# A change to a kernel

A Trainium2 kernel in raw Bass. Each change is traced through the code before it is run; then its result is given, and at the end why.

## The inputs

From the reference program:

~~~python
D_MODEL = 1024
BATCH = 1
SEQ = 256
DEPTH = 2
HEAD_DIM = 64
NSA_HEADS = 6
NSA_KV_GROUPS = 2
NSA_REP = NSA_HEADS // NSA_KV_GROUPS
N_BRANCH = 3
CMP_LEN = 32
CMP_STRIDE = 16
CMP_HIDDEN = 2 * HEAD_DIM
SEL_BLOCK = 64
SEL_TOP_N = 16
WINDOW = 512
NSA_Q_BLOCK = 32
MLA_HEADS = 5
MLA_Q_RANK = 256
MLA_KV_RANK = 128
MLA_NOPE_DIM = 64
MLA_ROPE_DIM = 32
MLA_V_DIM = 64
ATTN_Q_BLOCK = 128
RET_HEADS = 5
RET_CHUNK = 128
ROPE_THETA = 500000.0
PARTIAL_ROPE_DIM = HEAD_DIM // 4
RET_THETA = 10000.0
D_FF = 4 * D_MODEL
NORM_EPS = 1e-6
NEG_INF = -1e30
FORCE_SCORE = 1e9
NSA_Q_W = NSA_HEADS * HEAD_DIM
NSA_KV_W = NSA_KV_GROUPS * HEAD_DIM
NSA_GATE_W = NSA_HEADS * N_BRANCH
MLA_OUT_W = MLA_HEADS * MLA_V_DIM
RET_W = RET_HEADS * HEAD_DIM
MIX_WIDTH = NSA_Q_W + MLA_OUT_W + RET_W
IN_SIZES = (NSA_Q_W, NSA_KV_W, NSA_KV_W, NSA_KV_W, NSA_KV_W, NSA_KV_W, NSA_KV_W, NSA_GATE_W,
            MLA_Q_RANK, MLA_KV_RANK, MLA_ROPE_DIM, RET_W, RET_W, RET_W, RET_W)
CTX_LEN = 256
def setup_inputs(seed=0):
    out = dict(first_inputs(seed))
    for name, value in second_inputs(seed + 1).items():
        if name != "x":
            out[name + "_2"] = value
    return out
def setup_inputs(seed=0):
    import zlib
    import numpy as np
    out = dict(_drawn_inputs(seed))
    spreads = {}
    factors = {'ln1_gain': 2.784,
     'cmp_pos_k': 8.0,
     'mla_q_norm': 8.0,
     'mla_kv_norm': 8.0,
     'ret_gn_gain': 6.633,
     'final_gain': 2.807,
     'ctx_2': 3.464,
     'ab_b_ada_2': 8.0,
     'ab_norm_g_2': 8.0,
     'ab_conv_b_2': 8.0,
     'ab_ln_g_2': 8.0,
     'ab_ln_b_2': 8.0,
     'ab_q_norm_g_2': 8.0,
     'ab_k_norm_g_2': 8.0,
     'cd_b_ada_2': 8.0,
     'cd_norm_g_2': 7.008,
     'cd_rpb_2': 8.0}
    for name, (base, spread) in spreads.items():
        noise = np.random.default_rng([zlib.crc32(name.encode()), seed]).standard_normal(out[name].shape)
        drawn = base * np.exp(spread * noise) if base else spread * noise
        out[name] = __import__('jax').numpy.asarray(drawn.astype(out[name].dtype))
    for name, factor in factors.items():
        out[name] = (out[name] * factor).astype(out[name].dtype)
    return out
~~~

## The kernel

This version passes the check below. Parts that the changes do not touch are left out, as marked.

~~~python
from contextlib import ExitStack, contextmanager
import numpy as np
import concourse.bass as bass
from concourse import mybir
F32 = mybir.dt.float32
F32R = mybir.dt.float32r
I32 = mybir.dt.int32
ALU = mybir.AluOpType
ACT = mybir.ActivationFunctionType
AX = mybir.AxisListType
P = 128
D = 1024
KC = D // P
SEQ = 256
TT = SEQ // P
# ... lines 16 to 21 left out
SLAB = 4096
HALF = SLAB // 2
SLOTS = 5
PART = SLAB // 4
PARTS = 3
ROW_RSTD = 56
AHEAD = 2
BANK = 512
# ... lines 30 to 36 left out
N_IN = 2866
W_IN_SLABS = -(-N_IN // BANK)
NSA_PAIRS = ((0, 3), (1, 4), (2, 5))
# ... lines 40 to 42 left out
ROPE_N = 56
AB_VAL0, AB_GATE0, AB_Q0, AB_K0, AB_V0, AB_Z0, AB_N = 0, 512, 1024, 1536, 1664, 1792, 2816
# ... lines 45 to 51 stand in the diff
OFF_DIAGONAL = GRID_W - 1 - N_DC // 2
LAYER_SLABS = [("w_in", W_IN_SLABS), ("cmp_k", 1), ("cmp_v", 1), ("small", 1), ("adapt0", 1), ("adapt1", 2),
               ("adapt3", 3), ("w_out", 2), ("ffn", 16)]
ADA_NAMES = ("ab_ada", "cd_ada")
ADA_SLABS = 3 * D // BANK
# ... lines 57 to 62 stand in the diff
SECOND_SLABS = [("ab_in", 6), ("ab_out", 2), ("cd_in", 6), ("cd_out", 2)]
SMALL_W = 2 * 480 + 640 + 2 * HD
UQ0, UKV0, W2K0, W2V0 = 0, 960, 1600, 1664
class InOrder:
    def __init__(self, engine, done):
        self.engine, self.done, self.n = engine, done, 0
    def __call__(self, instruction):
        self.n += 1
        instruction.then_inc(self.done, 1)
        self.engine.wait_ge(self.done, self.n)
def slab_plan():
    halves, first, first_part, n_parts = [], {}, {}, 0
    uses = [((name, layer), name, layer * n, n) for layer in range(DEPTH) for name, n in LAYER_SLABS]
    uses += [(name, name, 0, n) for name, n in SECOND_SLABS]
    for key, name, at, n in uses:
# ... lines 78 to 86 left out
        for i in range(n):
            for c0 in (0, HALF):
# ... lines 89 to 94 stand in the diff
def build_program(nc, dram, out):
    plan, first, first_part = slab_plan()
    with ExitStack() as ctx:
        def sbuf(name, shape, dt=F32):
            return ctx.enter_context(nc.sbuf_tensor(name, shape, dt))
        ring = sbuf("ring", [P, SLOTS, HALF])
        w_hi, w_lo = sbuf("w_hi", [P, PARTS, PART], F32R), sbuf("w_lo", [P, PARTS, PART], F32R)
        x = sbuf("x", [P, 4, D])
        mixed = sbuf("mixed", [P, 4, D])
# ... lines 104 to 117 left out
        rpb_rows = sbuf("rpb_rows", [D_HEADS * N_DR, 2 * GRID_W])
        gates = nc.dram_tensor("gates", (D,), F32, kind="Internal").ap()
        skew = nc.dram_tensor("skew", (D_HEADS, N_DR, 2 * GRID_W * GRID_W), F32, kind="Internal").ap()
        banks = ctx.enter_context(nc.psum_tensor("banks", [P, 8, BANK], F32))
        half_landed = [ctx.enter_context(nc.semaphore(f"half_landed{i}")) for i in range(SLOTS)]
# ... lines 123 to 125 left out
        part_used = ctx.enter_context(nc.semaphore("part_used"))
        x_here, tables_here, loaded = (ctx.enter_context(nc.semaphore(n)) for n in ("x_here", "tables_here", "loaded"))
        stored = ctx.enter_context(nc.semaphore("stored"))
        skew_here = ctx.enter_context(nc.semaphore("skew_here"))
        padded = ctx.enter_context(nc.semaphore("padded"))
        n_loaded, n_stages = [0], [0]
        def load_half(sp, i):
            if i >= len(plan):
                return
# ... lines 135 to 147 stand in the diff
            n = first_part[key] + q
            if q % 2 == 0:
# ... lines 150 to 152 left out
            nc.scalar.copy(w_hi[:, n % PARTS, :], part_source(key, q)).then_inc(hi_ready, 1)
# ... lines 154 to 162 left out
        for layer in range(DEPTH):
# ... lines 164 to 176 left out
        def multiply(dst, left, right, first_one, last_one, shares_bank=False):
            pairs = ((left[0], right[0]), (left[0], right[1]), (left[1], right[0]))
            for i, (a, b) in enumerate(pairs):
                mm = nc.tensor.matmul(dst, a, b, start=first_one and i == 0, stop=last_one and i == 2,
                                      skip_group_check=shares_bank)
            return mm
        def adapt_products(pe, layer, s, bank, signal=True):
# ... lines 184 to 202 left out
        def keep_busy(bank, n):
            for _ in range(n):
                nc.tensor.matmul(banks[:, bank, 0:P], ident[:], ident[:], start=True, stop=True)
        def advance(work, n=1000):
            for _ in range(n):
                next(work, None)
# ... lines 209 to 212 left out
        def stage(*names):
            n_stages[0] += 1
            sems = [nc.alloc_semaphore(f"{n}_{n_stages[0]}") for n in names]
            yield sems
            nc.clear_and_free_semaphores(sems)
            nc.all_engine_barrier()
# ... lines 219 to 223 left out
        NORM_SIGNALS = ("squares_summed", "norm_step", "norm_rstd", "scaled", "scaled_too", "x_turned", "norm_high",
                        "norm_whole", "norm_low")
        def norm_programs(signals, hidden, tiles, scales, shifts=None, spare=None, load_rest=None, power=None):
# ... lines 227 to 326 left out
            def before_pair(pe, q):
                low_here(pe, 2 * q + 2)
                if shared == 1 and q < 2:
                    turn(4 + 2 * q)
# ... lines 331 to 337 stand in the diff
                    norm["before_pair"](pe, q)
# ... lines 339 to 350 stand in the diff
        def multiply_features(pe, key, s, hidden, tokens, here=None):
            hi, lo = hidden
            for q in range(4):
# ... lines 354 to 356 left out
                wh, wl = part(key, 4 * s + q)
                for kk in range(2):
                    k = 2 * q + kk
                    for f in range(4):
                        cols = slice(f * P, (f + 1) * P)
                        left = (wh[:, kk, cols], wl[:, kk, cols])
                        right = (hi[:, k, 0:tokens], lo[:, k, 0:tokens])
                        if tokens == BANK:
                            mm = multiply(banks[:, 4 * (s % 2) + f, :], left, right, k == 0, k == KC - 1)
                        else:
# ... lines 367 to 372 stand in the diff
            with stage("turned", "copied0", "copied1", "tables_here") as (
                    turned, copied0, copied1, tables_here), nc.Block() as block:
                @block.sync
                def _(sp):
                    for dst, name in loads:
                        sp.dma_start(dst[:], dram[name]).then_inc(tables_here, 16)
# ... lines 379 to 407 left out
        def copy_out(engine, dst, src, scale=None, bias=None):
# ... lines 409 to 415 left out
        def project_features(key, hidden, fgT, qT, kT, v_rows, silu_z, fourier_y, tables, load_bias, mask_bias, norm_of,
# ... lines 417 to 424 left out
            with stage("evacuated", "bias_here", "tables_here", "gates_here", "tanh_ready", "channels_ready",
# ... lines 426 to 432 left out
                    nc.sbuf_tensor("cd_whole", [P, 2, SEQ], F32) as spare, \
# ... lines 434 to 547 left out
                def _(dve):
# ... lines 549 to 593 left out
                    for b in range(C_GROUPS // 2):
                        dve.wait_ge(product_ready, 2 * b + 2)
                        dve.wait_ge(evacuated, Z + 2)
                        nc.vector.scalar_tensor_tensor(
                            out=fourier_y[:, 2 * b:2 * b + 2, :].rearrange("p f s -> p (f s)"), in0=banks[:, 6 + b, :],
# ... lines 599 to 605 stand in the diff
                @block.tensor
                def _(pe):
                    if conditions:
# ... lines 609 to 615 stand in the diff
                    else:
                        keep_busy(6, 3)
# ... lines 618 to 623 left out
                def _(dve):
                    def add_products(s):
                        cols = slice(s * BANK, (s + 1) * BANK)
                        products_done(dve, key, s)
                        if gates is not None:
                            for t in tiles:
                                nc.vector.tensor_tensor(mixed[:, t, cols], banks[:, 4 * s + t, :],
                                                        gates[t // 2][:, cols], ALU.mult).then_inc(gated, 1)
                        for i, t in enumerate(tiles):
                            src = banks[:, 4 * s + t, :]
                            if gates is not None:
                                dve.wait_ge(gated, s * len(tiles) + i + 1)
                                src = mixed[:, t, cols]
                            nc.vector.tensor_tensor(x[:, t, cols], src, x[:, t, cols], ALU.add)
                    for q in range(8):
                        split_own(split_lo, dve, key, q)
                        if conditions and q == 2:
                            add_biases(dve, 1, 7, turned, ada_ready)
                            find_scales(dve, ada_ready)
# ... lines 643 to 649 stand in the diff
            S, T, O = 0, 4, 6
            TURN, VALUES, WEIGH = 2, 4, 5
            SUMS = 6
            with stage("scores_ready", "max_ready", "probs_ready", "probs_turned",
# ... lines 654 to 697 left out
                def _(dve):
# ... lines 699 to 703 left out
                    def step_both(i, w):
# ... lines 705 to 710 left out
                        if done is not None:
                            R = len(done["rows"])
# ... lines 713 to 749 left out
                def _(act):
# ... lines 751 to 762 left out
                    def copy_turned(i):
# ... lines 764 to 767 left out
                        nc.scalar.copy(probsT[:, i % 2, 0:w], banks[:, T + i % 2, 0:w]).then_inc(turned_copied, 1)
# ... lines 769 to 773 left out
        def attend_turned(units, buffers, finish_vector, finish_scalar):
            probs, probsT, nmax, total, inverse = buffers
# ... lines 776 to 782 stand in the diff
                    scores_ready, max_ready, probs_ready, scaled, probs_turned, turned_copied,
                    values_ready, dve_step, y_ready, high_ready), nc.Block() as block:
                @block.tensor
                def _(pe):
# ... lines 787 to 820 left out
                    scores(0)
# ... lines 822 to 827 stand in the diff
                            values(i - VALUES)
                    keep_busy(0, 6)
                @block.vector
                def _(dve):
# ... lines 832 to 842 left out
                    def row_max(i, src, r):
# ... lines 844 to 848 left out
                        if m < n:
                            so_far = nmax[:, i % SUMS, r + 1:r + 2]
                            dve.wait_ge(dve_step, note(nc.vector.tensor_reduce(so_far, src[:, c0 + m:c0 + n], AX.X,
                                                                               ALU.min)))
                        here = src[:, c0:c0 + m]
                        return nc.vector.tensor_tensor_reduce(here, here, mask, 1.0, so_far, ALU.add, ALU.min, least)
                    def invert(w):
                        dve.wait_ge(probs_ready, w + 1)
                        here = inverse[:, w % 3, 0:len(units[w]["rows"])]
                        return note(nc.vector.reciprocal(here, total[:, w % SUMS, 0:len(units[w]["rows"])]))
                    def scale(w):
                        for r, (_, _, c0, n, _, _, _) in enumerate(units[w]["rows"]):
# ... lines 861 to 867 stand in the diff
                        if i < n_units:
# ... lines 869 to 874 left out
                def _(act):
                    def exponential(i):
# ... lines 877 to 881 left out
                        src = banks[:, S + i % 4, :]
# ... lines 883 to 887 left out
                    def copy_turned(i):
                        act.wait_ge(probs_turned, i + 1)
                        if i >= TURNED:
# ... lines 891 to 897 stand in the diff
                            copy_turned(i - TURN)
                        finish_scalar(act, i, y_ready, high_ready)
        def rope(dve, step, v, cos, sin, half, temps):
            advance(rope_steps(dve, step, v, cos, sin, half, temps))
        def rope_steps(dve, step, v, cos, sin, half, temps):
            T, H = v.shape[1], v.shape[2]
# ... lines 904 to 917 left out
        def first_block():
            with ExitStack() as local:
                def sb(name, shape, dt=F32):
                    return local.enter_context(nc.sbuf_tensor(name, shape, dt))
# ... lines 922 to 952 left out
                            def copy(engine, bank, dst=dst, h0=h0, hs=hs, n=n, scale=scale):
                                return copy_out(engine, dst[:, h0:h0 + len(hs), :],
                                                bank[0:MLA_QK, 0:n].rearrange("p (h s) -> p h s", h=len(hs)),
                                                scale)
# ... lines 957 to 1056 left out
        def scope(layer):
            with ExitStack() as local:
                yield lambda name, shape, dt=F32: local.enter_context(nc.sbuf_tensor(f"{name}_{layer}", shape, dt))
        def causal_unit(qT, kT, vs, causal, weigh, gates=None):
# ... lines 1061 to 1063 left out
        def add_weigh(column):
            def weigh(t, product, inverse):
                here = mixed[:, t, column:column + HD]
# ... lines 1067 to 1073 left out
        def project_and_prepare(layer, hidden, widths, proj, four, cosT, sinT, gn_gain, branch, find_angles,
                                angles, norm_of, load_rest):
# ... lines 1076 to 1084 stand in the diff
                    norm["sync"](sp)
                    sp.dma_start(gn_gain[:], dram["gn_gain"][layer:layer + 1, :].broadcast_to([P, RET_H * HD])
# ... lines 1087 to 1089 left out
                    sp.wait_ge(loaded, n_loaded[0])
                    if layer == 0:
# ... lines 1092 to 1116 stand in the diff
                        last.then_inc(evacuated, 1)
                    for q in range(4 * n_slabs):
                        split_own(split_hi, act, key, q)
                        if layer == 0 and q == 10:
                            act.wait_ge(angles_ready, 1)
                            nc.scalar.activation(sinT[:], angles[0], ACT.Sin)
                            nc.scalar.activation(cosT[:], angles[1], ACT.Sin).then_inc(angles_turned, 1)
                            nc.scalar.activation(cond_t[:], cond, ACT.Tanh, scale=0.5).then_inc(cond_tanh, 1)
                        if q >= 5 and q % 4 == 1:
                            copy_products(q // 4 - 1)
                        if q == 14:
                            act.wait_ge(evacuated, GATE0 // BANK + 1)
# ... lines 1129 to 1204 left out
                def copy(engine, bank):
                    src = bank[g * HD:(g + 1) * HD, kv * SEQ:(kv + 1) * SEQ].rearrange("p (m e) -> p m e", e=2)
                    return copy_out(engine, k2[parity * HD:(parity + 1) * HD, kv, g, :], src[:, :, parity])
# ... lines 1208 to 1419 left out
        def retain(layer, proj, fT, decay, gn_gain, four):
            heads = [(fT[0:HD, 3, :], fT[0:HD, 5, :]), (fT[HD:P, 3, :], fT[HD:P, 5, :]),
# ... lines 1422 to 1426 left out
            with stage("scores_ready", "faded_ready", "values_ready", "dve_step", "sums_ready", "rstd_ready",
                       "pool_step", "turned", "ada_ready") as (
                    scores_ready, faded_ready, values_ready, dve_step, sums_ready, rstd_ready, pool_step, turned,
# ... lines 1430 to 1435 stand in the diff
                    if layer == 0:
                        for s, bank in ((3, 7), (4, 0), (5, 1)):
# ... lines 1438 to 1494 left out
        def turn_mixed(turned_y, T):
# ... lines 1496 to 1498 left out
            with stage("turned", "high_ready") as (turned, high_ready), nc.Block() as block:
# ... lines 1500 to 1510 left out
                def _(act):
                    for g in range(n_groups):
                        act.wait_ge(turned, g + 1)
                        nc.scalar.copy(hi[:, g * per:(g + 1) * per, 0:T * P],
                                       banks[:, g, :].rearrange("p (k s) -> p k s", k=per)).then_inc(high_ready, 1)
                @block.vector
                def _(dve):
                    for g in range(n_groups):
                        dve.wait_ge(high_ready, g + 1)
# ... lines 1520 to 1522 left out
        def feed_forward(layer, sb2, hidden, norm_of):
            hi, lo = hidden
            key = ("ffn", layer)
            relu, square = sb2("relu", [P, 4, SEQ]), sb2("square", [P, 4, SEQ])
# ... lines 1527 to 1534 stand in the diff
                    if layer == DEPTH - 1:
                        load_const(sp, x[:, TT:2 * TT, :], dram["ctx"])
# ... lines 1537 to 1542 left out
                def _(pe):
# ... lines 1544 to 1559 left out
                    def down(i, g):
                        pe.wait_ge(u_ready, g + 1)
                        for q in range(4):
                            pe.wait_ge(part_ready, first_part[key] + 4 * i + q + 1)
                            wh, wl = [w.rearrange("p k n -> p (k n)") for w in part(key, 4 * i + q)]
                            for t in range(TT):
                                tok = slice(t * P, (t + 1) * P)
                                for n in range(2):
                                    cols = slice(n * BANK, (n + 1) * BANK)
                                    mm = multiply(banks[:, 4 + 2 * t + n, :],
# ... lines 1570 to 1575 stand in the diff
                        (up if name == "w_up" else down)(i, g)
                    keep_busy(0, 8)
                @block.scalar
                def _(act):
                    norm["scalar"](act)
                    def activate(i, g):
                        products_done(act, key, i)
                        if g >= 1:
                            act.wait_ge(square_ready, g)
                        nc.scalar.activation(relu[:], hidden_banks(g), ACT.Relu).then_inc(relu_ready, 1)
                        act.wait_ge(square_ready, g + 1)
# ... lines 1587 to 1595 left out
                def _(dve):
                    norm["vector"](dve)
                    def activate(g):
                        dve.wait_ge(relu_ready, g + 1)
                        nc.vector.tensor_tensor(square[:], relu[:], relu[:], ALU.mult).then_inc(square_ready, 1)
                        dve.wait_ge(high_ready, g + 1)
                        nc.vector.tensor_tensor(u_lo[:, g % 2, :, :], square[:], u_hi[:, g % 2, :, :].bitcast(F32),
                                                ALU.subtract).then_inc(u_ready, 1)
                    for i in range(2 * FFN_GROUPS):
                        for q in range(PARTS):
                            split_own(split_lo, dve, key, 4 * i + q)
                        if i >= 1 and FFN_ORDER[i - 1][0] == "w_up":
# ... lines 1608 to 1617 stand in the diff
                                                           op0=ALU.mult, op1=ALU.add)
        def final_norm(gain_dram, store):
# ... lines 1620 to 1654 left out
        def second_block():
            with ExitStack() as local:
                def sb(name, shape, dt=F32):
                    return local.enter_context(nc.sbuf_tensor(name, shape, dt))
# ... lines 1659 to 1704 left out
                with scope("cd") as sb2:
# ... lines 1706 to 1740 left out
                    for k in range(D_HEADS // 2):
                        for t in own:
                            for h in (2 * k, 2 * k + 1):
                                lanes = slice(h % 2 * HD, (h % 2 + 1) * HD)
                                vs = [v_rows[:, t2, h * HD:(h + 1) * HD] for t2 in range(4)]
                                units.append({"rows": [(qT[lanes, k, t * P:(t + 1) * P], kT[lanes, k, :], 0, BANK, vs,
                                                        bias[:, t * D_HEADS + h, :],
# ... lines 1748 to 1773 stand in the diff
                        attend_turned(units, (sb3("probs", [P, 4, BANK]), sb3("probsT", [P, 4, BANK])) + sums2,
                                      finish_vector, finish_scalar)
                    out_project("cd_out", turned_y, own, [gate_rows[:, 0, :]])
        def turn_conditions(pe, half, bank, turned):
# ... lines 1778 to 1780 left out
            mm.then_inc(turned, 1)
        def add_biases(dve, half, bank, turned, ada_ready):
            dve.wait_ge(turned, 1)
# ... lines 1784 to 1802 left out
        def copy_gates(act, n_gates, rows_ready):
            for v in range(n_gates):
                act.wait_ge(rows_ready, v + 1)
# ... lines 1806 to 1817 stand in the diff
                else:
                    ins = dve.scalar_tensor_tensor(out=convolved(c), in0=tap, scalar=conv_w[:, c, j:j + 1],
                                                   in1=convolved(c), op0=ALU.mult, op1=ALU.add)
                ins.then_inc(done, 1)
# ... lines 1822 to 1824 left out
        def project_and_convolve(key, hidden, proj, uT, conv_w, conv_b, head_gains, axial,
                                 norm_of):
# ... lines 1827 to 1836 stand in the diff
                    evacuated, tanh_ready, glu_ready, glu_turned, uT_ready, zeroed, tap_done,
                    weights_here, tables_here, sums_ready, pool_step, *signals), \
                    nc.sbuf_tensor("ab_whole", [P, 2, 2 * SEQ], F32) as spare, nc.Block() as block:
                norm = norm_programs(signals, hidden, *norm_of, spare=spare)
                squares = spare[:, 0, 0:HD]
                @block.sync
                def _(sp):
                    sp.dma_start(conv_w[:], dram["conv_w"]).then_inc(weights_here, 16)
                    sp.dma_start(head_gains[:], dram["rows"][:, 2 * BANK:2 * BANK + 2 * HD].broadcast_to([P, 2 * HD])
                                 ).then_inc(tables_here, 16)
                    sp.dma_start(axial[:], dram["axial"]).then_inc(tables_here, 16)
# ... lines 1848 to 1850 left out
                def _(pool):
# ... lines 1852 to 1854 left out
                    pool.wait_ge(sums_ready, 4 * H)
                    step(nc.gpsimd.tensor_scalar(rstd[:, 0:4 * H], sums[:, 0:4 * H], 1.0 / HD, EPS, ALU.mult, ALU.add))
                    step(nc.gpsimd.tensor_tensor(rstd[:, 0:4 * H], rstd[:, 0:4 * H], minus_half[:, 0:4 * H], ALU.pow))
                    q = rstd[:, 0:4 * H].rearrange("p (t h) -> p t h", t=4)[:, :, 0:B_HEADS]
# ... lines 1859 to 1913 stand in the diff
                def _(dve):
                    norm["vector"](dve)
# ... lines 1916 to 1931 stand in the diff
            H = B_HEADS + B_KV
            qk = proj[:, :, AB_Q0:AB_Q0 + H * HD].rearrange("p t (h d) -> p t h d", h=H)
# ... lines 1934 to 2057 left out
    cols = [c for pair in NSA_PAIRS for h in pair for c in range(h * HD, (h + 1) * HD)]
# ... lines 2059 to 2098 left out
    cols = list(range(AB_Q0))
# ... lines 2100 to 2109 left out
    tiles = lambda v: np.ascontiguousarray(np.asarray(v).reshape(-1, P, D).transpose(1, 0, 2))
# ... lines 2111 to 2129 left out
    order, split = _ab_order()
    d["ab_in"] = _slabs(np.asarray(a["ab_w_in_2"])[:, :, order])
    for to, of in (("ab_ada", "ab_w_ada_2"), ("ab_out", "ab_w_out_2"), ("cd_ada", "cd_w_ada_2"),
                   ("cd_in", "cd_w_in_2"), ("cd_out", "cd_w_out_2")):
# ... lines 2134 to 2149 left out
    arrays, dram = {}, {}
    for name, a in _layout(inputs).items():
        arrays[f"in_{name}"] = a
        dram[name] = nc.dram_tensor(f"in_{name}", a.shape, mybir.dt.from_np(a.dtype), kind="ExternalInput").ap()
# ... lines 2154 to 2157 left out
~~~

## The check

Each version is built for the chip and then run in the instruction-level simulator with its race detector on. The run must end, and the outputs must be finite and agree with the reference within bounds. A version can fail by a data race, a semaphore race, a deadlock, NaN or inf, wrong values, a read of memory that it has not written, or a refusal by the build. The simulator fills memory that was never written with NaN and refuses most reads of bytes that still belong to an earlier tile.

## Change 1, to the kernel above

~~~diff
--- before.py
+++ after.py
@@ -45,7 +45,7 @@
 B_HEADS, B_KV = 8, 2
 CONV_W, CONV_PAD = 31, 15
 CONV_TILES = 4
-TAPS_WITH_SLABS = 74
+TAPS_WITH_SLABS = 78
 CD_F0, CD_Q0, CD_K0, CD_V0, CD_Z0, CD_N = 0, 512, 1024, 1536, 2048, 3072
 D_HEADS, C_GROUPS = 8, 4
 GRID_W, ROWS, N_DR, N_DC = 64, 4, 7, 31
@@ -57,6 +57,7 @@
 ADA_HALVES = {"adapt0": (0, 2), "adapt1": (2, 6), "adapt3": (6, 12)}
 WHOLE = ("cmp_k", "cmp_v", "small")
 COL_GROUPS, GROUP_COLS = 4, 32
+GLU, GLU_COLS = "ab_glu", BANK // 2
 FFN_GROUPS = DFF // BANK
 FFN_ORDER = [("w_up", 0)] + [u for g in range(1, FFN_GROUPS) for u in (("w_up", g), ("w_down", g - 1))]
 FFN_ORDER.append(("w_down", FFN_GROUPS - 1))
@@ -89,6 +90,8 @@
                 if name == "ffn":
                     name_of, g = FFN_ORDER[i]
                     halves.append((name_of, at // 2 + g, c0, HALF))
+                elif name == "ab_in" and i < 2:
+                    halves.append((GLU, i, c0, HALF))
                 else:
                     halves.append((name, at + i, c0, HALF))
     return halves, first, first_part
@@ -135,13 +138,21 @@
             if i >= SLOTS:
                 sp.wait_ge(half_used, i - SLOTS + 1)
             name, at, c0, width = plan[i]
+            if name == GLU:
+                for of in range(2):
+                    cols = slice(of * GLU_COLS, (of + 1) * GLU_COLS)
+                    sp.dma_start(ring[:, i % SLOTS, :].rearrange("p (k n) -> p k n", n=BANK)[:, :, cols],
+                                 dram["ab_in"][of, :, c0:c0 + HALF].rearrange("p (k n) -> p k n", n=BANK)[
+                                     :, :, at * GLU_COLS:(at + 1) * GLU_COLS]).then_inc(half_landed[i % SLOTS], 16)
+                return
             sp.dma_start(ring[:, i % SLOTS, 0:width], dram[name][at, :, c0:c0 + width]).then_inc(
                 half_landed[i % SLOTS], 16)
         def load_behind(sp, key, n_slabs, halves=2):
             for i in range(first[key], first[key] + halves * n_slabs):
                 load_half(sp, i + SLOTS)
         def half_here(engine, i):
-            engine.wait_ge(half_landed[i % SLOTS], 16 * (i // SLOTS + 1))
+            n_transfers = sum(2 if plan[j][0] == GLU else 1 for j in range(i % SLOTS, i + 1, SLOTS))
+            engine.wait_ge(half_landed[i % SLOTS], 16 * n_transfers)
         def part_source(key, q):
             return ring[:, (first[key] + q // 2) % SLOTS, (q % 2) * PART:(q % 2 + 1) * PART]
         def split_hi(act, key, q):
@@ -331,7 +342,7 @@
                     turn(5 + 2 * q)
             return {"sync": loads, "vector": on_vector, "gpsimd": on_gpsimd, "scalar": on_scalar,
                     "tensor": on_tensor, "before_pair": before_pair, "rstd": norm_rstd}
-        def multiply_slab(pe, key, s, hidden, width, tiles, norm=None, behind=None):
+        def multiply_slab(pe, key, s, hidden, width, tiles, norm=None, behind=None, tile_done=None):
             hi, lo = hidden
             for q in range(4):
                 if norm is not None and s == 0:
@@ -339,12 +350,15 @@
                 n = first_part[key] + 4 * s + q
                 pe.wait_ge(part_ready, n + 1)
                 wh, wl = part(key, 4 * s + q)
-                for kk in range(2):
+                by_tile = tile_done is not None and q == 3
+                for kk, t in ([(kk, t) for t in tiles for kk in range(2)] if by_tile else
+                              [(kk, t) for kk in range(2) for t in tiles]):
                     k = 2 * q + kk
-                    for t in tiles:
-                        cols = slice(t * P, (t + 1) * P)
-                        mm = multiply(banks[:, 4 * (s % 2) + t, 0:width], (hi[:, k, cols], lo[:, k, cols]),
-                                      (wh[:, kk, 0:width], wl[:, kk, 0:width]), k == 0, k == KC - 1)
+                    cols = slice(t * P, (t + 1) * P)
+                    mm = multiply(banks[:, 4 * (s % 2) + t, 0:width], (hi[:, k, cols], lo[:, k, cols]),
+                                  (wh[:, kk, 0:width], wl[:, kk, 0:width]), k == 0, k == KC - 1)
+                    if by_tile and kk == 1 and t != tiles[-1]:
+                        mm.then_inc(tile_done, 1)
                 mm.then_inc(part_used, 1)
                 if behind is not None:
                     behind(q)
@@ -367,6 +381,11 @@
                             mm = multiply(banks[:, 4 * (s % 2) + f // 2, (f % 2) * SEQ:(f % 2 + 1) * SEQ], left, right,
                                           k == 0 and f % 2 == 0, k == KC - 1, shares_bank=True)
                 mm.then_inc(part_used, 1)
+        def tile_here(engine, key, s, i, tiles, tile_done):
+            if i < len(tiles) - 1:
+                engine.wait_ge(tile_done, i + 1)
+            else:
+                products_done(engine, key, s)
         def products_done(engine, key, s):
             engine.wait_ge(part_used, first_part[key] + 4 * (s + 1))
         def transpose_groups(groups, busy, loads=()):
@@ -599,7 +618,8 @@
                             scalar=0.5, in1=silu_z[:, 2 * b:2 * b + 2, :].rearrange("p f s -> p (f s)"),
                             op0=ALU.mult, op1=ALU.mult)
         def out_project(key, turned_y, tiles, gates=None, conditions=False):
-            with stage("gated", "turned", "ada_ready") as (gated, turned, ada_ready), nc.Block() as block:
+            with stage("gated", "turned", "ada_ready", "tile_done") as (gated, turned, ada_ready, tile_done), \
+                    nc.Block() as block:
                 @block.sync
                 def _(sp):
                     load_behind(sp, key, 2)
@@ -609,7 +629,7 @@
                         turn_conditions(pe, 1, 7, turned)
                     keep_busy(6, 4 if conditions else 7)
                     for s in range(2):
-                        multiply_slab(pe, key, s, turned_y, BANK, tiles)
+                        multiply_slab(pe, key, s, turned_y, BANK, tiles, tile_done=tile_done if s else None)
                     if len(tiles) == 4:
                         pe.wait_ge(gated, 4)
                         keep_busy(0, 10)
@@ -643,7 +663,16 @@
                         if q == 6:
                             add_products(0)
                     split_ahead(split_lo, dve, key)
-                    add_products(1)
+                    cols = slice(BANK, 2 * BANK)
+                    for i, t in enumerate(tiles):
+                        tile_here(dve, key, 1, i, tiles, tile_done)
+                        src = banks[:, 4 + t, :]
+                        if gates is not None:
+                            nc.vector.tensor_tensor(mixed[:, t, cols], src, gates[t // 2][:, cols],
+                                                    ALU.mult).then_inc(gated, 1)
+                            dve.wait_ge(gated, len(tiles) + i + 1)
+                            src = mixed[:, t, cols]
+                        nc.vector.tensor_tensor(x[:, t, cols], src, x[:, t, cols], ALU.add)
         def attend(units, buffers, aside=None):
             probs, probsT, nmax, total, inverse = buffers
             n_units = len(units)
@@ -776,7 +805,7 @@
             n_units = len(units)
             HELD, TURNED = probs.shape[1], probsT.shape[1]
             S, T = 0, 4
-            TURN, VALUES, SCALE = 2, 3, 2
+            TURN, VALUES, SCALE = 3, 5, 2
             SUMS = 6
             with stage("scores_ready", "max_ready", "probs_ready", "scaled", "probs_turned", "turned_copied",
                        "values_ready", "dve_step", "y_ready", "high_ready") as (
@@ -822,6 +851,8 @@
                     for i in range(n_units + VALUES + 1):
                         if i % 2 == 1 and i + 1 < n_units:
                             scores(i + 1)
+                            if i == 1:
+                                keep_busy(T + 1, 8)
                         if TURN <= i < n_units + TURN:
                             turn(i - TURN)
                         if i % 2 == 1 and 0 <= i - VALUES < n_units:
@@ -861,7 +892,7 @@
                             here = probs[:, w % HELD, c0:c0 + n]
                             last = nc.vector.tensor_scalar(here, here, inverse[:, w % 3, r:r + 1], None, ALU.mult)
                         last.then_inc(scaled, 1)
-                    for i in range(n_units + SCALE + 6):
+                    for i in range(n_units + VALUES + 4):
                         w = i - SCALE
                         if 0 <= w < n_units:
                             inverted = invert(w)
@@ -891,7 +922,7 @@
                             act.wait_ge(values_ready, i - TURNED + 1)
                         w = units[i]["width"]
                         nc.scalar.copy(probsT[:, i % TURNED, 0:w], banks[:, T + i % 2, 0:w]).then_inc(turned_copied, 1)
-                    for i in range(n_units + TURN + 6):
+                    for i in range(n_units + VALUES + 4):
                         if i < n_units:
                             exponential(i)
                         if TURN <= i < n_units + TURN:
@@ -1076,9 +1107,9 @@
             key, n_slabs = ("w_in", layer), len(widths)
             temps = [four[:, i, :] for i in range(4)]
             with stage("evacuated", "dve_step", "pool_step", "sums_ready", "rstd_ready", "tanh_ready", "gain_here",
-                       "cond_tanh", "angles_ready", "angles_turned", *NORM_SIGNALS) as (
+                       "cond_tanh", "angles_ready", "angles_turned", "tile_done", *NORM_SIGNALS) as (
                     evacuated, dve_step, pool_step, sums_ready, rstd_ready, tanh_ready, gain_here, cond_tanh,
-                    angles_ready, angles_turned, *signals), nc.Block() as block:
+                    angles_ready, angles_turned, tile_done, *signals), nc.Block() as block:
                 norm = norm_programs(signals, hidden, *norm_of, load_rest=load_rest)
                 @block.sync
                 def _(sp):
@@ -1092,25 +1123,25 @@
                         sp.dma_start(rpb_rows[:, OFF_DIAGONAL:OFF_DIAGONAL + N_DC],
                                      dram["rpb"][:, 0, :].rearrange("d n -> n d"), allow_slow_non_contiguous=True
                                      ).then_inc(skew_here, 16)
-                        sp.wait_ge(skew_here, 16)
-                        sp.dma_start(skew.rearrange("h r (n c) -> (h r) n c", c=2 * GRID_W),
-                                     rpb_rows[:].unsqueeze(1).broadcast_to([D_HEADS * N_DR, GRID_W, 2 * GRID_W])
-                                     ).then_inc(skew_here, 16)
                 @block.tensor
                 def _(pe):
                     norm["tensor"](pe)
                     for s in range(n_slabs):
                         if s >= 2:
                             pe.wait_ge(evacuated, s - 1)
-                        multiply_slab(pe, key, s, hidden, widths[s], (0, 1), norm)
+                        multiply_slab(pe, key, s, hidden, widths[s], (0, 1), norm,
+                                      tile_done=tile_done if s == n_slabs - 1 else None)
                     keep_busy(7, 8)
                 @block.scalar
                 def _(act):
                     norm["scalar"](act)
                     def copy_products(s):
-                        products_done(act, key, s)
+                        if s < n_slabs - 1:
+                            products_done(act, key, s)
                         act.wait_ge(norm["rstd"], 1)
                         for t in range(TT):
+                            if s == n_slabs - 1:
+                                tile_here(act, key, s, t, range(TT), tile_done)
                             last = nc.scalar.activation(proj[:, t, s * BANK:s * BANK + widths[s]],
                                                         banks[:, 4 * (s % 2) + t, 0:widths[s]], ACT.Copy,
                                                         scale=rstd[:, ROW_RSTD + t:ROW_RSTD + t + 1])
@@ -1430,6 +1461,11 @@
                     ada_ready), nc.Block() as block:
                 @block.sync
                 def _(sp):
+                    if layer == 0:
+                        sp.wait_ge(skew_here, 16)
+                        sp.dma_start(skew.rearrange("h r (n c) -> (h r) n c", c=2 * GRID_W),
+                                     rpb_rows[:].unsqueeze(1).broadcast_to([D_HEADS * N_DR, GRID_W, 2 * GRID_W])
+                                     ).then_inc(skew_here, 16)
                     load_behind(sp, ("adapt3", layer), 3)
                 @block.scalar
                 def _(act):
@@ -1527,8 +1563,8 @@
             u_hi, u_lo = (sb2(n, [P, 2, 4, SEQ], F32R) for n in ("u_hi", "u_lo"))
             def hidden_banks(g):
                 return banks[:, 2 * (g % 2):2 * (g % 2) + 2, :].rearrange("p b (f s) -> p (b f) s", f=2)
-            with stage("relu_ready", "square_ready", "high_ready", "u_ready", *NORM_SIGNALS) as (
-                    relu_ready, square_ready, high_ready, u_ready, *signals), nc.Block() as block:
+            with stage("relu_ready", "square_ready", "high_ready", "u_ready", "tile_done", *NORM_SIGNALS) as (
+                    relu_ready, square_ready, high_ready, u_ready, tile_done, *signals), nc.Block() as block:
                 norm = norm_programs(signals, hidden, *norm_of, power=-1)
                 @block.sync
                 def _(sp):
@@ -1570,6 +1606,8 @@
                                                   (u_hi[:, g % 2, q, tok], u_lo[:, g % 2, q, tok]),
                                                   (wh[:, cols], wl[:, cols]), g == 0 and q == 0,
                                                   g == FFN_GROUPS - 1 and q == 3)
+                                    if g == FFN_GROUPS - 1 and q == 3 and 2 * t + n < 3:
+                                        mm.then_inc(tile_done, 1)
                             mm.then_inc(part_used, 1)
                     norm["tensor"](pe)
                     for i, (name, g) in enumerate(FFN_ORDER):
@@ -1608,10 +1646,10 @@
                             activate(FFN_ORDER[i - 1][1])
                         split_own(split_lo, dve, key, 4 * i + PARTS)
                     split_ahead(split_lo, dve, key)
-                    products_done(dve, key, 2 * FFN_GROUPS - 1)
                     dve.wait_ge(norm["rstd"], 1)
                     for t in range(TT):
                         for n in range(2):
+                            tile_here(dve, key, 2 * FFN_GROUPS - 1, 2 * t + n, range(4), tile_done)
                             here = x[:, t, n * BANK:(n + 1) * BANK]
                             nc.vector.scalar_tensor_tensor(out=here, in0=banks[:, 4 + 2 * t + n, :],
                                                            scalar=rstd[:, ROW_RSTD + t:ROW_RSTD + t + 1], in1=here,
@@ -1748,26 +1786,26 @@
                                                         value_chunk(k)[lanes, t * P:(t + 1) * P])],
                                               "width": BANK})
                     def finish_vector(dve, i, values_ready, y_ready, high_ready):
-                        if i == 2:
+                        if i == 6:
                             dve.wait_ge(high_ready, 1)
                             nc.vector.tensor_tensor(y_lo[:, 0:4, :], y_fourier, y_hi[:, 0:4, :].bitcast(F32),
                                                     ALU.subtract)
-                        k = (i - 8) // 4
-                        if i % 4 == 0 and 0 <= k < D_HEADS // 2:
+                        k = (i - 10) // 4
+                        if i % 4 == 2 and 0 <= k < D_HEADS // 2:
                             dve.wait_ge(values_ready, 4 * (k + 1))
                             nc.vector.scalar_tensor_tensor(out=y_attend[:, k, :], in0=value_chunk(k), scalar=0.5,
                                                            in1=silu_z[:, 4 + k, :], op0=ALU.mult,
                                                            op1=ALU.mult).then_inc(y_ready, 1)
-                        k = (i - 9) // 4
-                        if i % 4 == 1 and 0 <= k < D_HEADS // 2:
+                        k = (i - 11) // 4
+                        if i % 4 == 3 and 0 <= k < D_HEADS // 2:
                             dve.wait_ge(high_ready, k + 2)
                             nc.vector.tensor_tensor(y_lo[:, 4 + k, :], y_attend[:, k, :], y_hi[:, 4 + k, :].bitcast(F32),
                                                     ALU.subtract)
                     def finish_scalar(act, i, y_ready, high_ready):
-                        if i == 0:
+                        if i == 3:
                             nc.scalar.copy(y_hi[:, 0:4, :], y_fourier).then_inc(high_ready, 1)
-                        k = (i - 8) // 4
-                        if i % 4 == 0 and 0 <= k < D_HEADS // 2:
+                        k = (i - 10) // 4
+                        if i % 4 == 2 and 0 <= k < D_HEADS // 2:
                             act.wait_ge(y_ready, k + 1)
                             nc.scalar.copy(y_hi[:, 4 + k, :], y_attend[:, k, :]).then_inc(high_ready, 1)
                     with scope("cd_attend") as sb3:
@@ -1806,12 +1844,12 @@
                 nc.scalar.copy(gate_rows[:, v, :].rearrange("p (b n) -> p b n", b=2), banks[:, 2 * v:2 * v + 2, :])
         def convolution_taps(uT, conv_w, conv_b, first_tap, last_tap, done, uT_ready):
             dve = nc.vector
-            order = [(j, c) for j in range(CONV_W) for c in range(CONV_TILES)]
+            order = [(j, c) for half in ((0, 1), (2, 3)) for j in range(CONV_W) for c in half]
             for n, (j, c) in list(enumerate(order))[first_tap:last_tap]:
                 if j == 0:
                     dve.wait_ge(uT_ready, c + 1)
-                elif n - CONV_TILES >= first_tap:
-                    dve.wait_ge(done, n - CONV_TILES - first_tap + 1)
+                elif n - CONV_TILES // 2 >= first_tap:
+                    dve.wait_ge(done, n - CONV_TILES // 2 - first_tap + 1)
                 tap = uT[:, c, :, j:j + SEQ]
                 if j == 0:
                     ins = dve.tensor_scalar(convolved(c), tap, conv_w[:, c, 0:1], conv_b[:, c:c + 1], ALU.mult, ALU.add)
@@ -1827,10 +1865,10 @@
             n_slabs = -(-AB_N // BANK)
             widths = [min(BANK, AB_N - s * BANK) for s in range(n_slabs)]
             tiles = range(4)
-            TURN_AT, UT_AT = 2, 10
-            GLU_BANK = 4 * ((TURN_AT + 1) % 2)
+            UT_AT = (7, 11)
             H = B_HEADS + B_KV
             HEADS_A_PART = 8
+            squares_in_order = [t * H + h for heads in (range(B_HEADS), range(B_HEADS, H)) for t in range(4) for h in heads]
             with stage("evacuated", "tanh_ready", "glu_ready", "glu_turned", "uT_ready", "zeroed", "tap_done",
                        "weights_here", "tables_here", "sums_ready", "pool_step",
                        *NORM_SIGNALS) as (
@@ -1859,55 +1897,57 @@
                     nc.gpsimd.tensor_scalar(q, q, -HD ** -0.5, None, ALU.mult)
                 @block.tensor
                 def _(pe):
-                    def turn_glu(q):
-                        if q != 1:
-                            return
-                        pe.wait_ge(glu_ready, 4)
-                        for c in range(4):
+                    def turn_glu(half):
+                        pe.wait_ge(glu_ready, 4 * (half + 1))
+                        for c in (2 * half, 2 * half + 1):
                             for t in tiles:
-                                mm = nc.tensor.transpose(banks[:, GLU_BANK + c, t * P:(t + 1) * P],
+                                mm = nc.tensor.transpose(banks[:, 4 * half + c % 2, t * P:(t + 1) * P],
                                                          mixed[:, t, BANK + c * P:BANK + (c + 1) * P], ident[:])
                             mm.then_inc(glu_turned, 1)
                     norm["tensor"](pe)
                     for s in range(n_slabs):
                         if s >= 2:
                             pe.wait_ge(evacuated, 4 * (s - 1))
-                        if s == TURN_AT + 1:
-                            pe.wait_ge(uT_ready, 4)
+                        if s in (2, 3):
+                            pe.wait_ge(uT_ready, 2 * (s - 1))
                         multiply_slab(pe, key, s, hidden, widths[s], tiles, norm,
-                                      turn_glu if s == TURN_AT else None)
+                                      (lambda q, s=s: turn_glu(s - 1) if q == 0 else None) if s in (1, 2) else None)
                     pe.wait_ge(evacuated, 4 * (n_slabs - 1))
-                    keep_busy(0, 36)
+                    keep_busy(0, 4)
                 @block.scalar
                 def _(act):
                     norm["scalar"](act)
                     def copy_products(s):
                         products_done(act, key, s)
                         for t in tiles:
-                            nc.scalar.copy(proj[:, t, s * BANK:s * BANK + widths[s]],
-                                           banks[:, 4 * (s % 2) + t, 0:widths[s]]).then_inc(evacuated, 1)
-                            if s == 1:
-                                act.wait_ge(evacuated, 4 + t + 1)
-                                nc.scalar.activation(mixed[:, t, 0:BANK], proj[:, t, AB_GATE0:AB_GATE0 + BANK],
+                            here = banks[:, 4 * (s % 2) + t, 0:widths[s]]
+                            if s < 2:
+                                nc.scalar.activation(proj[:, t, s * GLU_COLS:(s + 1) * GLU_COLS], here[:, GLU_COLS:BANK],
                                                      ACT.Tanh, scale=0.5).then_inc(tanh_ready, 1)
+                            else:
+                                nc.scalar.copy(proj[:, t, s * BANK:s * BANK + widths[s]], here).then_inc(evacuated, 1)
                     for q in range(4 * n_slabs):
                         split_own(split_hi, act, key, q)
                         if q >= 5 and q % 4 == 1:
                             copy_products(q // 4 - 1)
-                        if q == UT_AT:
+                        if q in UT_AT:
+                            half = UT_AT.index(q)
                             act.wait_ge(zeroed, 1)
-                            for c in range(4):
+                            for c in (2 * half, 2 * half + 1):
                                 act.wait_ge(glu_turned, c + 1)
                                 nc.scalar.activation(uT[:, c, :, CONV_PAD:CONV_PAD + SEQ],
-                                                     banks[:, GLU_BANK + c, :].rearrange(
+                                                     banks[:, 4 * half + c % 2, :].rearrange(
                                                          "p (s n) -> p s n", s=2),
                                                      ACT.Copy, scale=0.5).then_inc(uT_ready, 1)
-                        n0 = (q - 18) * HEADS_A_PART
-                        for n in range(max(n0, 0), min(n0 + HEADS_A_PART, 4 * H)):
+                        if q in (14, 18):
+                            act.wait_ge(evacuated, 4 * (q // 4))
+                        n0 = (q - 14) * HEADS_A_PART
+                        for i in range(max(n0, 0), min(n0 + HEADS_A_PART, 4 * H)):
+                            n = squares_in_order[i]
                             c0 = AB_Q0 + n % H * HD
                             nc.scalar.activation(squares, proj[:, n // H, c0:c0 + HD], ACT.Square,
                                                  accum_out=sums[:, n:n + 1]).then_inc(sums_ready, 1)
-                            act.wait_ge(sums_ready, n + 1)
+                            act.wait_ge(sums_ready, i + 1)
                     split_ahead(split_hi, act, key)
                     copy_products(n_slabs - 1)
                 @block.vector
@@ -1916,16 +1956,20 @@
                     more = convolution_taps(uT, conv_w, conv_b, 0, TAPS_WITH_SLABS, tap_done, uT_ready)
                     for q in range(4 * n_slabs):
                         split_own(split_lo, dve, key, q)
-                        if q == 9:
+                        if q in (5, 9):
+                            half = q // 4 - 1
                             for t in tiles:
-                                dve.wait_ge(tanh_ready, t + 1)
+                                dve.wait_ge(tanh_ready, 4 * half + t + 1)
+                                cols = slice(half * GLU_COLS, (half + 1) * GLU_COLS)
                                 nc.vector.scalar_tensor_tensor(
-                                    out=mixed[:, t, BANK:D], in0=mixed[:, t, 0:BANK], scalar=1.0,
-                                    in1=proj[:, t, 0:BANK], op0=ALU.add, op1=ALU.mult).then_inc(glu_ready, 1)
-                        if q == UT_AT + 1:
+                                    out=mixed[:, t, BANK + cols.start:BANK + cols.stop], in0=proj[:, t, cols],
+                                    scalar=1.0, in1=banks[:, 4 * half + t, 0:GLU_COLS], op0=ALU.add,
+                                    op1=ALU.mult).then_inc(glu_ready, 1)
+                                dve.sem_inc(evacuated, 1)
+                        if q == UT_AT[0]:
                             dve.wait_ge(weights_here, 16)
-                        if q > UT_AT:
-                            advance(more, 6 if q < 4 * (n_slabs - 1) else 2)
+                        if q >= UT_AT[0]:
+                            advance(more, 3 if q in (7, 9) else 6 if q < 4 * (n_slabs - 1) else 2)
                     advance(more)
                     split_ahead(split_lo, dve, key)
         def prepare_axial_heads(proj, gains, axial, flat):
~~~

### Trace

1. The hunks, in order.
- TAPS_WITH_SLABS goes from 74 to 78, and GLU/GLU_COLS=256 are added.
- `slab_plan` renames the first two ab_in slabs. `load_half` issues two DMAs for them, and `half_here` counts transfers.
- `multiply_slab` gains `tile_done`, and `tile_here` is new. Users are out_project (banks 4+t), project_and_prepare and feed_forward.
- attend_turned: TURN 3, VALUES 5, loop ends, and a `keep_busy(T + 1, 8)`.
- The skew store moves to retain.
- finish_vector/finish_scalar steps shift.
- Convolution taps run by tile pairs.
- project_and_convolve: GLU in two halves, using banks 0-7, proj 0:512, mixed 512:1024, and `evacuated`, `tanh_ready`, `glu_ready`, `glu_turned`, `uT_ready`, `sums_ready`.

2. Ring loads. A half holds 4 k of 512 columns. For `at`=0, of=0 copies value columns 0:256 to 0:256 of each k, and of=1 copies gate columns 0:256 to 256:512. `at`=1 takes 256:512 of each. Both DMAs add 16 to one slot semaphore. Could a count be met with one DMA still in flight? `n_transfers` sums every transfer of that slot up to i, and the slot's next load waits for `half_used`, so the awaited value is the full total. The Trainium skill's DMA page asks for the full count, and that is what is awaited.

3. `multiply_slab` with q == 3 runs t outside kk. `k == 0` occurs only at q=0, so each bank still starts once and ends at k=7. For tiles (0,1), t=0 kk=1 gives tile_done 1, and the last product carries `part_used`. One instruction never gets both, because `t != tiles[-1]`. The reader of bank t runs while PE writes bank t+1, which is a different bank.

4. out_project, slab 1. Gated reaches len(tiles) from slab 0; each new product makes it len+i+1, and the add waits for exactly that. PE's `pe.wait_ge(gated, 4)` is met by slab 0. The spare products behind that wait go to bank 0, outside 4..7.

5. feed_forward. In the last group's q=3, the order (t,n) raises tile_done at 2t+n = 0,1,2, and the fourth rides on part_used. The reader takes banks 4,5,6,7 in that order. In project_and_prepare the last slab is s=5 (2866 columns, 6 slabs), banks 4 and 5, while `keep_busy(7, 8)` uses bank 7.

6. Skew. The rpb load raises skew_here to 16 in the first stage. In retain, layer 0, `sp.wait_ge(skew_here, 16)` precedes the store, which brings it to 32. skew_here is not a stage semaphore, so the stage's clear does not touch it. The readers' wait stands in left-out lines; the final total is unchanged.

7. attend_turned, 16 units, HELD=TURNED=4. ACT step 4 reuses probs slot 0, which needs turn(0), at PE step 3. That needs scaled(0), DVE step 2. PE step 5: turn(2), then values(0), needing copies 0 and 1 from ACT steps 3 and 4. copy_turned(4), at ACT step 7, waits for values_ready 1 from PE step 5. The cycle does not close. The last: turn(15) at PE step 18, values(14) at 19, in a loop that ends at 21. finish k=3 falls at i=22 and 23, and DVE and ACT loop to 24.
 For k=0, DVE step 10 waits for values_ready 4, from PE step 7; ACT step 10 then waits for y_ready 1; DVE step 11 waits for high_ready 2. high_ready 1 comes from ACT step 3, awaited by DVE step 6. `keep_busy(T + 1, 8)` writes bank 5 before turn(1) on the same PE queue, after the prior stage's barrier.

8. GLU half 0. PE puts slab 0 in banks 0-3. ACT q=5 waits for the products and writes tanh of columns 256:512 to proj 0:256. DVE q=5 waits for tanh_ready 1..4 and multiplies by bank t columns 0:256; one PSUM input only, so it is legal. The result lands in mixed 512:768. PE, after part 4, waits for glu_ready 4 and turns c=0,1 into banks 0,1, while slab 1 uses 4-7. ACT q=7 needs part 4 used, then reads banks 0,1 into uT; PE slab 2 waits for uT_ready 2. DVE q=7 begins taps with uT_ready 1; it has already made split_lo(7), so PE can finish slab 1.

9. GLU half 1. ACT q=9 takes banks 4-7 and writes proj 256:512; DVE q=9 writes mixed 768:1024. PE after part 8 waits for glu_ready 8 and turns c=2,3 into banks 4,5; ACT q=11 empties them; slab 3 waits for uT_ready 4. Column ranges match `BANK + c * P`.

10. `dve.sem_inc(evacuated, 1)` is not attached to the multiplication. Can PE overwrite a bank still being read? The Trainium skill warns that an increment on a trailing sequencer instruction is no completion signal. PE, however, has waited for glu_ready 4 within slab 1 before slab 2 writes banks 0-3, and for glu_ready 8 within slab 2 before slab 3 writes 4-7. Those increments sit on the multiplications themselves.

11. Can ACT's increments of `evacuated` stand in for DVE's? Wait 4 at slab 2 sees DVE alone. Wait 8 at slab 3: ACT's first increment follows products_done(2), which needs parts 10 and 11. DVE makes split_lo(10) and (11) after its eighth sem_inc on its own queue. So the eighth precedes ACT's ninth. Later waits are 12 and 16, then 20 at the end: ACT only.

12. Squares. q=14 waits for evacuated 12 (slab 2, all of Q, copied at q=13); q=18 waits for 16 (slab 3, holding K). q=14..17 take 32 Q heads, q=18 the 8 K heads: 40 in all, as the pool awaits. sums_ready follows i, and sums columns follow n.

13. Taps. Pairs (0,1) take n=0..61, (2,3) n=62..123. n-2 is the same tile's previous tap, and j == 0 waits for uT instead. Counts: q=7:3, 8:6, 9:3, 10..19: 60, making 72; four trips of 2 reach 78. n=62 falls at q=18, after uT_ready 4 at q=11. n=78 is j=8, c=2, in the later stage with a fresh `done`. Where `convolved(c)` lies is left out; taps now start at q=7, before mixed 768:1024 and proj 256:512 are written at q=9, so an overlap cannot be excluded from printed lines. The removal of writes to mixed 0:512 is consistent with its being there, and no fault is shown.

14. No fault was found. The riskiest new access is PE's reuse of banks 0-3 after DVE's direct PSUM read, closed by `pe.wait_ge(glu_ready, 4 * (half + 1))`. The residue is the unseen home of `convolved` and the unattached increment. The forecast is a pass.

Verdict before the run: it passes the check (chance of passing: 77 in 100).

### Result

The version passed the check. It also gave the right result on a Trainium2 chip.

## Why change 1 passed

A near version failed with a data race:

~~~text
RaceCondition: Single-core race (core 0)
READ(proj_ab) without proper synchronization with prior op WRITE(proj_ab) which is Activation instruction #491, but this READ is only synchronized with Activation instructions through #486.
Prior Instruction I-9062 : ACT TensorCopy wait:S[part_used]>=204 out=[dt.float32@proj_ab_set+1024:[[11264, 128], [1, 512]]] in=[dt.float32@banks_set:[[4096, 128], [1, 512]]]  update:S[evacuated_22]++1
Current Instruction I-9069 : ACT Activation out=[dt.float32@ab_whole_set:[[1024, 128], [1, 64]], dt.float32@sums_set:[[96, 128], [1, 1]]] in=[dt.float32@proj_ab_set+1024:[[11264, 128], [1, 64]], 0, 1, 0] func=ActivationFunctionType.Square  update:S[sums_ready_22]++1
~~~

From that version to this one:

~~~diff
--- before.py
+++ after.py
@@ -1940,4 +1940,6 @@
                                                          "p (s n) -> p s n", s=2),
                                                      ACT.Copy, scale=0.5).then_inc(uT_ready, 1)
+                        if q in (14, 18):
+                            act.wait_ge(evacuated, 4 * (q // 4))
                         n0 = (q - 14) * HEADS_A_PART
                         for i in range(max(n0, 0), min(n0 + HEADS_A_PART, 4 * H)):
~~~

The place that could most easily break is ScalarE reading back what it has just written. At q=13 `copy_products(2)` copies slab 2 into `proj` columns 1024:1536; at q=14 the first `ACT.Square` reads `c0 = AB_Q0`, 1024. Both are on one engine. The line that orders them is `if q in (14, 18): act.wait_ge(evacuated, 4 * (q // 4))`.

The near version differs only by lacking that wait. Its message names the pair: I-9062, the TensorCopy writing proj_ab+1024 (update `evacuated_22`), and I-9069, the Square reading 64 columns at proj_ab+1024. The read was ordered only through Activation #486, the write was #491. So the rule comes from the message: queue order alone does not order this read after this write.

The wait at q=14 asks for 12. Eight come from DVE's `dve.sem_inc(evacuated, 1)`, and ACT adds four copies of slab 2, so 12 means all four have finished. At q=18 it asks for 16, which includes slab 3 with the K columns. The message does not name a K read; the `sums_ready` waits of q=17, issued after slab 3's copies, likely cover it already.

In the kernel before the change, the first Square of slab 2's columns came only at q=18, after the `products_done(act, key, s)` wait of slab 3 at q=17; that wait likely ordered it, since slab 3's last parts need ScalarE splits issued after the copies of q=13.

The trace in hindsight. Step 12 decided it: "q=14 waits for evacuated 12 (slab 2, all of Q, copied at q=13)" is the line that the near version lacked, though the step never says that the copy and the Square share one engine and need it. Step 11 supports it by showing which increments fill the count.

Step 14 named PE's reuse of banks 0-3 as the riskiest access; that access is sound, but the near version broke elsewhere.

Step 13 is loose in "making 72; four trips of 2 reach 78": 72 + 3 × 2 = 78, so three trips reach it, assuming one tap a step, and the fourth finds none left.

Step 13 left the home of `convolved` open, and steps 6, 7 and 8 lean partly on left-out waits. The result settles those doubts for this version: no race was reported and the values agreed.

To carry over. When a change moves a ScalarE read to just after a ScalarE write of the same SBUF columns, look for a wait that shows that write finished, such as one whose count includes that write's own increment, or an explicit drain between them, since issue order did not satisfy the race check here.
